# A change to a kernel

A Trainium2 kernel in raw Bass for eight cores. Each change is traced through the code before it is run; then its result is given, and at the end why.

## The inputs

From the reference program:

~~~python
D_MODEL = 1024
BATCH = 1
SEQ = 512
DEPTH = 1
DEC_BATCH = 1
DEC_SEQ = 32
PAST_LEN = 1024
CHUNK = 64
EPS = 1e-6
H_A = 8
Q_LORA = 384
KV_LORA = 256
NOPE = 64
ROPE = 32
V_A = 64
ROPE_THETA = 10000.0
Q_BLOCK = 128
MLA_SCALE = (NOPE + ROPE) ** -0.5
H_B = 8
DH_B = 64
BAND_PREV = 8
BAND = (BAND_PREV + 1) * CHUNK
WINDOW_B = BAND_PREV * CHUNK
REL_CLIP = 256
BAND_SCALE = DH_B ** -0.5
PEER_HEADS = 8
N_KEYS = 128
N_EXPERTS = N_KEYS * N_KEYS
D_KEY = 256
TOPK = 16
PEER_BLOCK = 128
PLE_DIM = 256
IN_SPLITS = (Q_LORA, KV_LORA, ROPE, H_B * DH_B, H_B * DH_B, H_B * DH_B, D_MODEL, D_MODEL)
IN_COLS = sum(IN_SPLITS)
kernel_name = "hybrid_mla_band_peer_stream_step"
_drawn_inputs = setup_inputs
def setup_inputs(seed: int = 0) -> dict:
    key = jax.random.key(seed)
    ks = iter(jax.random.split(key, 40))
    nrm = lambda shape, s=1.0: jax.random.normal(next(ks), shape, jnp.float32) * s
    gain = lambda shape: 1.0 + nrm(shape, 0.05)
    wb = min(WINDOW_B, PAST_LEN)
    return {
        "x_prompt": nrm((BATCH, SEQ, D_MODEL)),
        "x_sample": nrm((DEC_BATCH, DEC_SEQ, D_MODEL)),
        "cache_latent": nrm((DEPTH, DEC_BATCH, PAST_LEN, KV_LORA)),
        "cache_krope": nrm((DEPTH, DEC_BATCH, PAST_LEN, ROPE)),
        "cache_band_k": nrm((DEPTH, DEC_BATCH, wb, H_B, DH_B)),
        "cache_band_v": nrm((DEPTH, DEC_BATCH, wb, H_B, DH_B)),
        "p_prompt": nrm((DEPTH, BATCH, SEQ, PLE_DIM)),
        "p_sample": nrm((DEPTH, DEC_BATCH, DEC_SEQ, PLE_DIM)),
        "g_mix": gain((DEPTH, D_MODEL)),
        "w_in": nrm((DEPTH, D_MODEL, IN_COLS), D_MODEL ** -0.5),
        "g_q_lora": gain((DEPTH, Q_LORA)),
        "g_kv_lora": gain((DEPTH, KV_LORA)),
        "w_uq": nrm((DEPTH, Q_LORA, H_A * (NOPE + ROPE)), Q_LORA ** -0.5),
        "w_uk": nrm((DEPTH, KV_LORA, H_A, NOPE), KV_LORA ** -0.5),
        "w_uv": nrm((DEPTH, KV_LORA, H_A, V_A), KV_LORA ** -0.5),
        "rel_bias": nrm((DEPTH, H_B, 2 * REL_CLIP + 1), 0.1),
        "w_a_proj": nrm((DEPTH, H_A * V_A, D_MODEL), (H_A * V_A) ** -0.5),
        "w_b_proj": nrm((DEPTH, H_B * DH_B, D_MODEL), (H_B * DH_B) ** -0.5),
        "w_out": nrm((DEPTH, D_MODEL, D_MODEL), D_MODEL ** -0.5),
        "g_ffn": gain((DEPTH, D_MODEL)),
        "w_query": nrm((DEPTH, D_MODEL, PEER_HEADS * D_KEY), D_MODEL ** -0.5),
        "sub_keys": nrm((DEPTH, PEER_HEADS, 2, N_KEYS, D_KEY // 2), (D_KEY // 2) ** -0.5),
        "expert_u": nrm((DEPTH, N_EXPERTS, D_MODEL), D_MODEL ** -0.5),
        "expert_v": nrm((DEPTH, N_EXPERTS, D_MODEL), 0.5),
        "g_ple": gain((DEPTH, D_MODEL)),
        "w_ple_gate": nrm((DEPTH, D_MODEL, D_MODEL), D_MODEL ** -0.5),
        "w_ple_proj": nrm((DEPTH, PLE_DIM, D_MODEL), PLE_DIM ** -0.5),
        "g_final": gain((D_MODEL,)),
    }
def setup_inputs(seed=0):
    import zlib
    import numpy as np
    out = dict(_drawn_inputs(seed))
    spreads = {}
    factors = {'g_q_lora': 4.268, 'rel_bias': 3.13, 'g_ple': 6.317}
    for name, (base, spread) in spreads.items():
        noise = np.random.default_rng([zlib.crc32(name.encode()), seed]).standard_normal(out[name].shape)
        drawn = base * np.exp(spread * noise) if base else spread * noise
        out[name] = __import__('jax').numpy.asarray(drawn.astype(out[name].dtype))
    for name, factor in factors.items():
        out[name] = (out[name] * factor).astype(out[name].dtype)
    return out
~~~

## The kernel

This version passes the check below. Parts that the changes do not touch are left out, as marked.

~~~python
from contextlib import ExitStack
import numpy as np
import concourse.bass as bass
from concourse import mybir
F32 = mybir.dt.float32
F32R = mybir.dt.float32r
U32 = mybir.dt.uint32
ALU = mybir.AluOpType
ACT = mybir.ActivationFunctionType
AXX = mybir.AxisListType.X
AXXY = mybir.AxisListType.XY
CORES = 8
P = 128
D = 1024
KD = D // P
SEQ, SAMP, PAST = 512, 32, 1024
T = SEQ + SAMP
H2 = T // 2
CH = SEQ // CORES
OS = SAMP // CORES
R = CH + OS
OWN = SEQ - CH
QL, KVL, NOPE, ROPE = 384, 256, 64, 32
HEADS, PAIRS = 8, 4
NQ, NC = QL // P, KVL // P
LATW = KVL + 2 * ROPE
LATU = KVL + ROPE
LATQ = LATU // 4
MLA_SCALE = float(NOPE + ROPE) ** -0.5
BAND_SCALE = 0.125
WIN = 512
# ... lines 32 to 36 left out
REMOVED = -3e38
EPS = 1e-6
TT = 5
KB = PAST // P + 1
NK = 128
TOPK = 16
BUFS = 6
SLOTS, SLOT = 5, 4096
# ... lines 45 to 59 stand in the diff
GATE_PARTS = (slice(0, 352), slice(352, HALF))
# ... lines 61 to 66 stand in the diff
def pair_of(u):
    return u if u < SAMPLE_UNIT else u - 1
def schedule():
# ... lines 70 to 77 left out
    for u, first, end in ((1, 0, 8), (2, 10, 19), (3, 19, 28), (4, 30, 44)):
        for j in range(ROUTE_PARTS):
            beside[first + j * (end - first) // ROUTE_PARTS].append(("part", u, j))
    first = items.index((SAMPLE_UNIT + 1, 0))
# ... lines 82 to 94 left out
def accumulate(nc, out, pairs):
    n = len(pairs)
    for j, (lhs, rhs) in enumerate(pairs):
        last = nc.tensor.matmul(out, lhs, rhs, start=j == 0, stop=j == n - 1)
    return last
def layer(nc, d):
    with ExitStack() as outer:
        named = {}
        def S(name):
            if name not in named:
                named[name] = outer.enter_context(nc.semaphore(name))
            return named[name]
        def sb(c, name, shape, dtype=F32):
            return c.enter_context(nc.sbuf_tensor(name, shape, dtype))
        ps = outer.enter_context(nc.psum_tensor("banks", [P, 8, 512], F32))
        with ExitStack() as c:
            ring = sb(c, "ring", [P, SLOTS, SLOT])
        ring_low = sb(outer, "ring_low", [P, SLOTS, SLOT], F32R)
        const = sb(outer, "const", [P, C_END])
# ... lines 114 to 118 left out
        with ExitStack() as c:
            h_low = sb(c, "h_low", [P, KD, T], F32R)
            with ExitStack() as first:
# ... lines 122 to 125 left out
                cq_square = sb(first, "cq_square", [P, NQ, R])
                cq_rstd = sb(first, "cq_rstd", [P, R])
                cqT = sb(first, "cqT", [P, NQ, R])
# ... lines 129 to 135 left out
            hn = sb(c, "hn", [P, KD, R])
# ... lines 137 to 141 left out
            lat = sb(c, "lat", [P, TT, LATU])
# ... lines 143 to 170 left out
                oL = sb(late, "oL", [P, NC, HEADS, R])
            def in_place(tile, shape, letters):
                flat = tile.rearrange(f"p {letters} -> p ({letters})") if letters else tile
# ... lines 174 to 181 stand in the diff
            x_square = sb(c, "x_square", [P, KD, R])
            qTS = sb(c, "qTS", [P, 2, HEADS * 36])
            score = sb(c, "score", [P, 2, NK])
            top = sb(c, "top", [P, 2, TOPK])
            at = sb(c, "at", [P, 2, TOPK], U32)
            atf = sb(c, "atf", [P, 2, TOPK])
            cand = sb(c, "cand", [P, TOPK * TOPK])
            best = sb(c, "best", [P, TOPK])
            where = sb(c, "where", [P, TOPK], U32)
            part = sb(c, "part", [P, 2, TOPK], U32)
            partf = sb(c, "partf", [P, 2, TOPK])
            hit = sb(c, "hit", [P, 2, TOPK, TOPK])
            rest, left = hit[:, 0, :, :].rearrange("p (s a) b -> p s (a b)", s=2), hit[:, 1, :, :].rearrange("p a b -> p (a b)")
            pick = sb(c, "pick", [P, 2, TOPK])
            pickf = sb(c, "pickf", [P, TOPK])
            total = sb(c, "total", [P, 2])
            idx = sb(c, "idx", [P, PAIRS + 1, TOPK], U32)
# ... lines 199 to 212 left out
            buf = sb(c, "expert_rows", [P, BUFS, 2 * D])
            rep = sb(c, "hf_rep", [P, D])
            repS = sb(c, "hf_repS", [P, D])
            keys = sb(c, "keys", [P, 2 * HEADS, NK])
            ple_proj = sb(c, "ple_proj", [P, 2, D])
            spread = y_sample[:, :].rearrange("p (c t) -> p c t", c=KD)
            spent = qT[:, :, :, :].rearrange("p j s r -> p (j s r)")
            value2 = hfT[:, :, :].rearrange("p c t -> p (c t)")[:, 0:HALF]
            hpT, gate2 = spent[:, 0:HALF].rearrange("p (c t) -> p c t", c=KD), spent[:, HALF:2 * HALF]
            square2, y2 = buf[:, 0, 0:HALF], gate2
            gate_sample = repS
        def slot_in(name):
            before = [n for n, s in PANELS[1:] if s == SLOT_OF[name]]
            return S(f"slot_in{SLOT_OF[name]}"), 16 * (before.index(name) + 1)
        def panel(name, k, n, first=0):
            return ring[:, SLOT_OF[name], first:first + k * n].rearrange("p (k n) -> p k n", k=k)
        latw = panel("latent", KD, LATU)
        x_in = [panel(name, 2, T, first) for name, first in X_SLOTS]
        uqn, uqr = panel("up", NQ, 512), panel("up", NQ, 512, 1536)
# ... lines 232 to 234 left out
        bias = panel("uv_bias", PAIRS, SEQ, 1024)
        bcK, bcV = panel("band_cache", PAIRS, WIN), panel("band_cache", 4, 512, 2048)
        ple_gate = [panel("ple0", KD, HALF), ple1]
# ... lines 238 to 244 stand in the diff
            return x_in[c // 2][:, c % 2, :]
        def squared(c):
            return square[:, c if c < 2 else 1 + (c - 1) % 3, :]
        B_AT = [(b, slice(j * R, (j + 1) * R)) for b, n in ((2, 4), (3, 2), (4, 2)) for j in range(n)]
        OUT_AT = [(b, slice(j * R, (j + 1) * R)) for b, n in ((6, 4), (7, 2), (0, 1), (1, 1)) for j in range(n)]
        def columns(bank, n, width=R):
# ... lines 251 to 259 left out
        with nc.Block("layer") as block:
            @block.sync
            def _(sp):
                def load(tile, name, sem):
                    sp.dma_start(tile, d[name]).then_inc(S(sem), 16)
                def load_panel(name):
                    before = [n for n, s in PANELS if s == SLOT_OF[name]]
                    if name != before[0]:
                        for sem, value in USED[before[before.index(name) - 1]]:
                            sp.wait_ge(S(sem), value)
                    width = 3072 if name == "uv_bias" else d[name].shape[1]
                    sp.dma_start(ring[:, SLOT_OF[name], 0:width], d[name][:, 0:width]).then_inc(slot_in(name)[0], 16)
                load(gain[:, :], "gains", "gain_in")
                latent_rows = d["latent"].rearrange("p (c n) -> p c n", c=KD)
                for i in range(4):
# ... lines 275 to 282 stand in the diff
                load(gkv[:, :], "gkv", "rope_in")
                sp.wait_ge(S("squared"), KD)
                sp.wait_ge(S("high_ready"), KD)
                sp.wait_ge(S("tail_ready"), KD)
                sp.wait_ge(S("low_ready"), KD)
# ... lines 288 to 291 left out
                sp.dma_start(xT[:, :, :], d["xT"][:, :, OWN:OWN + R]).then_inc(S("tables_in"), 16)
# ... lines 293 to 301 left out
                sp.dma_start(d["o_latent"][CH:R, :], lat[0:OS, 4, 0:KVL]).then_inc(S("own_out"), 16)
                sp.wait_ge(S("krope_ready"), 1)
                sp.dma_start(d["o_krope"][0:CH, :], kr4[CH:P, 3, 0:ROPE]).then_inc(S("own_out"), 16)
                sp.dma_start(d["o_krope"][CH:R, :], kr4[0:OS, 4, 0:ROPE]).then_inc(S("own_out"), 16)
                sp.dma_start(d["o_kept"], d["band_kept"]).then_inc(S("results_out"), 16)
                for name in ("mla_cache", "uv_bias", "band_cache", "a_proj"):
                    load_panel(name)
                sp.wait_ge(S("bandK_in"), 2 * PAIRS)
                sp.dma_start(d["o_bk"], bandK[:, :, OWN:OWN + R]).then_inc(S("own_out"), 16)
                sp.wait_ge(S("bandV_in"), TT + 3)
# ... lines 312 to 329 stand in the diff
                sp.wait_ge(S("y_ready"), 1)
                for n in range(2):
                    sp.dma_start(d["o_y"][0:CH, HALF * n:HALF * (n + 1)], y2[CH * n:CH * (n + 1), :]).then_inc(S("results_out"), 16)
                sp.wait_ge(S("results_out"), 64)
            @block.gpsimd
            def _(pool):
                nc.gpsimd.memset(lat[:, 4, :], 0.0).then_inc(S("pool_step"), 1)
                nc.gpsimd.memset(qbS[:, :], 0.0).then_inc(S("pool_step"), 1)
                pool.wait_ge(S("pool_step"), 2)
                nc.gpsimd.memset(block_of[:, :], 0.0).then_inc(S("pool_step"), 1)
                pool.wait_ge(S("pool_step"), 3)
# ... lines 341 to 344 left out
                pool.wait_ge(S("pool_step"), 8)
                nc.gpsimd.memset(biasS[:, :], 0.0).then_inc(S("pool_step"), 1)
                pool.wait_ge(S("pool_step"), 9)
                pool.wait_ge(S("gain_in"), 16)
                for c in range(KD):
                    pool.wait_ge(S(f"x_in{c // 2}"), 32)
                    nc.gpsimd.tensor_scalar(h_tail[:, c, :], x_of(c)[:, OWN:T], gain[:, G_MIX + c:G_MIX + c + 1], None, ALU.mult
                                            ).then_inc(S("tail_ready"), 1)
                for n, name in ((2, "bk"), (4, "bv")):
# ... lines 354 to 361 stand in the diff
                                        ALU.mult).then_inc(S("pool_step"), 1)
                pool.wait_ge(S("hfT_in"), KD)
                pool.wait_ge(S("own_out"), 16 * 7)
                nc.gpsimd.memset(qTS[:, :, :], 0.0).then_inc(S("pool_step"), 1)
                nc.gpsimd.tensor_copy(spread[:, :, :].rearrange("p c (a t) -> p c a t", t=OS),
                                      hfT[:, :, CH:R].unsqueeze(2).to_broadcast([P, KD, SR, OS])).then_inc(S("pool_step"), 1)
                uv_halves = d["uv"].rearrange("e (h d) -> (e h) d", h=2)
                def gather_half(i, half, sem):
                    nc.gpsimd.indirect_dma_start(buf[:, i % BUFS, D * half:D * (half + 1)], None, uv_halves,
                                                 bass.IndirectOffsetOnAxis(idx_half[:, half, i - whole:i - whole + 1], 0)
                                                 ).then_inc(S(sem), 16)
                whole = len(items) - SPLIT
# ... lines 374 to 380 stand in the diff
                        continue
                    which = idxS[:, k:k + 1] if u == SAMPLE_UNIT else idx[:, u, k:k + 1]
                    nc.gpsimd.indirect_dma_start(buf[:, i % BUFS, :], None, d["uv"],
# ... lines 384 to 387 left out
            def _(pe):
                def await_panel(name):
# ... lines 390 to 395 stand in the diff
                    for t in range(TT - 1):
                        nc.tensor.matmul(ps[:, 2 + t, 0:LATU], h_high[:, c, t * P:(t + 1) * P], lat_high[:, c, :],
                                         start=c == 0, stop=False)
                    pe.wait_ge(S("low_ready"), c + 1)
# ... lines 400 to 423 left out
                def two_tiles(bank, at, w, col, rows, start, stop):
                    for n in range(2):
# ... lines 426 to 460 stand in the diff
                    if t == 0:
                        pe.wait_ge(S("bandK_in"), 2 * PAIRS)
                        pe.wait_ge(S("high_ready"), KD + 4)
                    for c in range(KD):
                        nc.tensor.matmul(out, h_high[:, c, rows], w_high[:, c, :], start=c == 0, stop=False)
# ... lines 466 to 474 stand in the diff
                def sample_values():
                    await_panel("bv")
                    pe.wait_ge(S("bandK_in"), 2 * PAIRS - 1)
                    w = panel("bv", KD, 512)
                    for c in range(KD):
                        for a in range(4):
# ... lines 481 to 496 stand in the diff
                    for a in range(4):
# ... lines 498 to 511 stand in the diff
                for f in range(NC):
                    for j in range(PAIRS):
                        for hh in range(2):
                            r = slice(64 * hh, 64 * hh + 64)
                            last = nc.tensor.matmul(ps[:, (6, 7, 2, 3)[2 * f + hh], j * R:(j + 1) * R],
# ... lines 517 to 527 stand in the diff
                pe.wait_ge(S("qlS_in"), 4)
                for f in range(NC):
                    for t in range(4):
# ... lines 531 to 533 left out
                for f in range(NC):
                    turned(ps[:, 7, f * SAMP:(f + 1) * SAMP], lat[0:SAMP, 4, f * P:(f + 1) * P], SAMP)
                turned(ps[:, 7, NC * SAMP:(NC + 1) * SAMP], kr4[0:SAMP, 4, :], SAMP).then_inc(S("c_turned"), 1)
# ... lines 537 to 548 stand in the diff
                for j in range(PAIRS):
                    two = slice(2 * j, 2 * j + 2)
                    for f in range(NC):
# ... lines 552 to 688 left out
                await_panel("b_proj")
                pe.wait_ge(S("oB_in"), 1)
                pe.wait_ge(S("oBS_in"), 2)
                w = panel("b_proj", PAIRS, D)
                for m in range(KD):
                    for p in range(PAIRS):
# ... lines 695 to 703 stand in the diff
                            pe.wait_ge(S("merged"), 1 + max(0, c // 2 - 1))
                        last = two_tiles(*OUT_AT[m], w[m // 4][:, c, :], (m % 4) * P, mergedT[:, c, :], c == 0, c == KD - 1)
                    if m in (3, 5, 6, 7):
                        last.then_inc(S("out_out"), 1)
                def sample_turned(out, tile):
                    return nc.tensor.transpose(out, tile, const[sr, C_IDENT + CH:C_IDENT + R])
                def rows_in(sample):
                    if not sample:
                        pe.wait_ge(S("x_ready"), 4)
                    for c in range(KD // 2):
                        for n in range(2):
                            if sample:
                                out, rows = ps[sr, 4 + n, c * P:(c + 1) * P], xT[:, 4 * n + c, CH:R]
                            else:
                                out, rows = ps[64 * n:64 * n + 64, 0, c * P:(c + 1) * P], xT[:, 4 * n + c, 0:CH]
# ... lines 719 to 864 left out
            def _(act):
# ... lines 866 to 868 left out
                def done(ins):
                    count[0] += 1
                    ins.then_inc(S("scalar_step"), 1)
                def after():
                    act.wait_ge(S("scalar_step"), count[0])
# ... lines 874 to 883 left out
                for i in range(4):
                    act.wait_ge(S(f"x_in{i}"), 32)
                    for c in (2 * i, 2 * i + 1):
                        nc.scalar.activation(h_high[:, c, :], x_of(c), ACT.Copy, scale=gain[:, G_MIX + c:G_MIX + c + 1]
                                             ).then_inc(S("high_ready"), 1)
                        if c % 2 == 0 and c > 0:
                            nc.scalar.activation(lat_high[:, c:c + 2, :], latw[:, c:c + 2, :], ACT.Copy
                                                 ).then_inc(S("lat_high_ready"), 1)
                    for c in (2 * i, 2 * i + 1):
# ... lines 893 to 900 stand in the diff
                    root(rstd[:, i, :], ps[:, (0, 7)[i], 0:H2], D, "rooted")
                root(rcol[:, 0:TT], ps[:, 7, 300:300 + TT], D, "rooted")
                act.wait_ge(S("pool_step"), 1)
                act.wait_ge(S("inverted"), 1)
                for t in range(TT):
# ... lines 906 to 909 left out
                    else:
                        for a in range(4):
                            r = slice(32 * a, 32 * a + SAMP)
                            part = nc.scalar.activation(lat[0:SAMP, t, LATQ * a:LATQ * (a + 1)], ps[r, 2 + t, 0:LATQ], ACT.Copy,
# ... lines 914 to 979 left out
                def band_softmax(j):
                    act.wait_ge(*((S("band_peaked"), j + 1) if j < PAIRS else (S("sample_peaked"), 2)))
                    tile, shift, total = ((prob[:, j, :], small[:, 24 + j:25 + j], small[:, 32 + j:33 + j]) if j < PAIRS else
# ... lines 983 to 1078 left out
            def _(dve):
                tensor_tensor, tensor_scalar, tensor_copy = nc.vector.tensor_tensor, nc.vector.tensor_scalar, nc.vector.tensor_copy
                count = [0]
                def done(ins):
                    count[0] += 1
                    ins.then_inc(S("vector_step"), 1)
                def after():
                    dve.wait_ge(S("vector_step"), count[0])
# ... lines 1087 to 1095 left out
                for c in range(KD):
                    dve.wait_ge(S("high_ready"), c + 1)
                    nc.vector.scalar_tensor_tensor(h_low[:, c, :], x_of(c), gain[:, G_MIX + c:G_MIX + c + 1],
                                                   h_high[:, c, :].bitcast(F32), ALU.mult, ALU.subtract
                                                   ).then_inc(S("low_ready"), 1)
                    if c % 2 == 0:
                        dve.wait_ge(S("lat_high_ready" if c > 1 else "lat_first_ready"), max(1, c // 2))
                        tensor_tensor(lat_low[:, c:c + 2, :], latw[:, c:c + 2, :], lat_high[:, c:c + 2, :].bitcast(F32),
                                      ALU.subtract).then_inc(S("lat_low_ready"), 1)
                    if c >= 2:
# ... lines 1106 to 1116 stand in the diff
                                  ).then_inc(S("bandK_in"), 1)
                values_low("bk", 1)
                dve.wait_ge(S("rooted"), 3)
                nc.vector.reciprocal(rcol[:, 0:TT], rcol[:, 0:TT]).then_inc(S("inverted"), 1)
                nc.vector.reciprocal(rstd[:, 1, :], rstd[:, 1, :]).then_inc(S("inverted"), 1)
                dve.wait_ge(S("inverted"), 2)
                dve.wait_ge(S("tail_ready"), KD)
                tensor_tensor(hn[:, :, :], h_tail[:, :, 0:R], rstd[:, 1, OWN - H2:OWN - H2 + R].unsqueeze(1).to_broadcast([P, KD, R]),
                              ALU.mult).then_inc(S("hn_ready"), 1)
# ... lines 1126 to 1136 left out
                half = ROPE // 2
# ... lines 1138 to 1167 left out
                for i in (1, 3):
                    dve.wait_ge(S("qlat_out"), i + 1)
                    for tile, cols, sem in ((qlP, slice(0, CH), "qlP_in"), (qlS, slice(CH, R), "qlS_in")):
# ... lines 1171 to 1174 left out
                dve.wait_ge(S("pool_step"), 2)
                for hh in range(2):
                    r = slice(64 * hh, 64 * hh + 64)
# ... lines 1178 to 1188 stand in the diff
                done(nc.vector.tensor_reduce(same_row[:, 0:SR], const[:, C_IDENT:C_IDENT + P].rearrange("p (a r) -> p r a", a=4),
                                             AXX, ALU.add))
                after()
# ... lines 1192 to 1302 left out
                for n, (first, end) in enumerate(((0, 4), (4, 6), (6, KD))):
                    rows = slice(first, end)
# ... lines 1305 to 1314 left out
                for n, (first, end) in enumerate(((0, 4), (4, 6), (6, 7), (7, KD))):
                    rows = slice(first, end)
                    tensor_tensor(xT[:, rows, :], xT[:, rows, :], columns((6, 7, 0, 1)[n], end - first), ALU.add
                                  ).then_inc(S("x_ready"), 1)
                def sixteen(lists):
# ... lines 1320 to 1330 left out
                    yield
                    after()
                    for value, spare, tops, index in lists:
# ... lines 1334 to 1339 stand in the diff
                    dve.wait_ge(S("score_in"), u + 1)
                    yield from sixteen([(score[r, s, :], rest[r, s, :], top[r, s, :], at[r, s, :]) for s in range(2)])
                    tensor_copy(atf[r], at[r]).then_inc(S("score_free"), 1)
                    done(tensor_tensor(cand[r, :].rearrange("p (a b) -> p a b", a=TOPK),
                                       top[r, 0, :].unsqueeze(2).to_broadcast([n, TOPK, TOPK]),
# ... lines 1345 to 1350 stand in the diff
                    done(tensor_copy(total[r, 1:2], best[r, 0:1]))
                    yield
                    after()
                    done(tensor_copy(partf[r], part[r]))
                    tensor_scalar(best[r, :], best[r, :], total[r, 1:2], None, ALU.subtract).then_inc(S("exp_wanted"), 1)
# ... lines 1356 to 1375 left out
                        tensor_copy(idx[r, u, :], pick[r, 0, :]).then_inc(S("idx_ready"), 1)
# ... lines 1377 to 1498 left out
def kernel(**inputs):
# ... lines 1500 to 1512 left out
    every["cq"] = tiled(w_in[:, :o[1]])
# ... lines 1514 to 1521 left out
    lat = v["cache_latent"][0, 0]
    every["mla_cache"] = np.concatenate([tiled(np.ascontiguousarray(lat.T)), tiled(lat)], 1)
    every["cache_krT"] = np.tile(v["cache_krope"][0, 0].T, (4, 1))
    every["a_proj"], every["b_proj"] = tiled(v["w_a_proj"][0]), tiled(v["w_b_proj"][0])
# ... lines 1526 to 1534 left out
    bk, bv = v["cache_band_k"][0, 0].reshape(WIN, 512), v["cache_band_v"][0, 0].reshape(WIN, 512)
    every["band_cache"] = np.concatenate([tiled(np.ascontiguousarray(bk.T)), tiled(bv)], 1)
# ... lines 1537 to 1541 left out
    const = np.zeros((P, C_END), np.float32)
# ... lines 1543 to 1554 left out
    half = ROPE // 2
# ... lines 1556 to 1563 left out
    for core in range(CORES):
# ... lines 1565 to 1567 left out
        rows = np.concatenate([own, ownS])
# ... lines 1569 to 1588 left out
        m["uv_bias"] = np.concatenate([tiled(v["w_uv"][0].reshape(KVL, HEADS * 64)), bias, biasS], 1)
# ... lines 1590 to 1611 left out
~~~

## The check

Each version is built for the chip and then run in the instruction-level simulator with its race detector on. The run must end, and the outputs must be finite and agree with the reference within bounds. A version can fail by a data race, a semaphore race, a deadlock, NaN or inf, wrong values, a read of memory that it has not written, or a refusal by the build. The simulator fills memory that was never written with NaN and refuses most reads of bytes that still belong to an earlier tile. The race detector takes semaphore waits and drains, with what follows from them, as order. Queue order serves between TensorE's matmuls and transposes, except in the row-tile case below; on another engine it does not order a compute instruction's write after an earlier compute instruction's read, whatever the distance. It also counts as data races, when nothing orders them, two engines on one PSUM bank and 32-partition quadrant, reads included; two matmuls from different row tiles of one tiling mode into one bank and quadrant; and two Pool instructions in which different Q7 cores both read or both write the same 16 partitions, the cores being counted from each operand's start partition. A wait on an engine's compute instruction covers its earlier compute instructions. Most reads of SBUF or PSUM bytes last written under another tensor's name are refused, padding included.

## Change 1, to the kernel above

~~~diff
--- before.py
+++ after.py
@@ -45,15 +45,15 @@
 C_IDENT, C_ONES, C_IOTA, C_PAIR, C_PAIRS, C_EPS, C_END = 0, 128, 256, 272, 400, 404, 405
 G_MIX, G_Q, G_PLE, G_FFN, G_END = 0, 8, 11, 19, 27
 PANELS = [("latent", 1), ("bk", 3), ("cq", 2), ("gate0", 4), ("up", 0), ("gate1", 1), ("bq", 2), ("gate2", 4), ("gate3", 1),
-          ("bv", 0), ("mla_cache", 2), ("uv_bias", 4), ("band_cache", 3), ("a_proj", 1), ("b_proj", 0), ("out0", 2),
-          ("out1", 4), ("query0", 1), ("query1", 3), ("query2", 0), ("query3", 2), ("ple0", 4)]
+          ("bv", 0), ("mla_cache", 2), ("uv_bias", 4), ("band_cache", 3), ("a_proj", 1), ("b_proj", 0), ("out1", 2),
+          ("query0", 4), ("query1", 3), ("query2", 1), ("query3", 0), ("ple0", 2)]
 SLOT_OF = dict(PANELS)
 X_SLOTS = [("up", 0), ("up", 2 * T), ("up", 4 * T), ("latent", KD * LATU)]
 USED = {"latent": [("lat_out", 5), ("squared", KD)], "cq": [("cq_out", 1)], "gate0": [("gate_out", 1)], "up": [("qlat_out", 4)],
         "gate1": [("gate_out", 2)], "bq": [("bq_out", 1)], "gate2": [("gate_out", 3)], "gate3": [("gate_out", 4)],
         "bk": [("bandK_out", 2 * PAIRS)], "bv": [("bandV_out", TT)], "mla_cache": [("sample_mixed", 1)],
         "uv_bias": [("oA_out", 1), ("biased", 5)], "band_cache": [("sample_mixed", 2)], "a_proj": [("a_out", 2)],
-        "b_proj": [("b_out", 3)], "out0": [("out_out", 4)], "out1": [("out_out", 4)], }
+        "b_proj": [("b_out", 3)], "out1": [("out_out", 4)], }
 UNITS = PAIRS + 1
 SAMPLE_UNIT = 2
 HALF = D // 2
@@ -61,6 +61,7 @@
 ROUTE_PARTS = 16
 EXP_PART = 10
 SAMPLE_STEPS = 9
+WARM = 16
 SPLIT = 2
 def picks_of(u):
     return SR * TOPK // P if u == SAMPLE_UNIT else TOPK
@@ -174,8 +175,10 @@
                 return flat[:, 0:shape[0] * shape[1]].rearrange("p (c t) -> p c t", c=shape[0])
             mergedT, xgT = in_place(cT[:, :, :], (KD, R), "f k"), in_place(qlP[:, :, :, :], (KD, R), "f h t")
             oAT, oBT = in_place(mask[:, :], (PAIRS, R), ""), in_place(krT[:, :], (PAIRS, R), "")
+            with ExitStack() as first:
+                w_high = sb(first, "w_high", [P, KD, 512], F32R)
+            out_first = sb(c, "out_first", [P, KD, 512])
             h_high = sb(c, "h_high", [P, KD, T], F32R)
-            w_high = sb(c, "w_high", [P, KD, 512], F32R)
         with ExitStack() as c:
             ple1 = sb(c, "ple1", [P, KD, HALF])
             qT = sb(c, "qT", [P, PAIRS, 2, P])
@@ -238,7 +241,7 @@
         steps = schedule()
         items = [s[1:] for s in steps if s[0] == "pick"]
         sr = slice(CH, R)
-        W_CUT = KD // 2
+        W_CUT, POOL_CUT = KD // 2, KD - 2
         def low(name):
             return ring_low[:, SLOT_OF[name], 0:KD * 512].rearrange("p (k n) -> p k n", k=KD)
         def x_of(c):
@@ -275,8 +278,11 @@
                     sp.dma_start(x_in[i], d["xT"][:, 2 * i:2 * i + 2, :]).then_inc(S(f"x_in{i}"), 16)
                     cut = slice(2 * i, 2 * i + 2)
                     sp.dma_start(latw[:, cut, :], latent_rows[:, cut, 0:LATU]).then_inc(S(f"x_in{i}"), 16)
+                half = W_CUT * 512
+                sp.dma_start(ring[:, SLOT_OF["bk"], 0:half], d["bk"][:, 0:half]).then_inc(S("bk_first_in"), 16)
                 load(const[:, :], "consts", "const_in")
-                for name in ("bk", "cq", "gate0"):
+                sp.dma_start(ring[:, SLOT_OF["bk"], half:2 * half], d["bk"][:, half:2 * half]).then_inc(slot_in("bk")[0], 16)
+                for name in ("cq", "gate0"):
                     load_panel(name)
                 load(rope_k[:, :, :], "rope_k", "rope_in")
                 load(rope_q[:, :], "rope_q", "rope_in")
@@ -312,18 +318,21 @@
                 sp.dma_start(d["o_bv"][0:CH, :], bandV[CH:P, 3, :]).then_inc(S("own_out"), 16)
                 sp.dma_start(d["o_bv"][CH:R, :], bandV[0:OS, 4, :]).then_inc(S("own_out"), 16)
                 load_panel("b_proj")
+                sp.dma_start(out_first[:, :, :].rearrange("p k n -> p (k n)"), d["out0"]).then_inc(S("out_first_in"), 16)
+                load(keys[:, :, :], "keys", "ffn_in")
                 load(ple1[:, :, :], "ple1", "last_in")
-                load(keys[:, :, :], "keys", "ffn_in")
                 load(ple_proj[:, :, :], "ple_proj", "last_in")
-                for name in ("out0", "out1", "query0"):
+                for name in ("out1", "query0"):
                     load_panel(name)
                 sp.wait_ge(S("prob_turned"), 2 * PAIRS)
                 sp.wait_ge(S("own_out"), 16 * 7)
                 load_panel("query1")
+                load_panel("query2")
+                sp.wait_ge(S("query_out"), 1)
                 load(g_fin[:, :], "g_fin", "last_in")
                 load(pT[:, :, :], "pT", "last_in")
                 load(g_fin2[:, :], "g_fin2", "last_in")
-                for name in ("query2", "query3", "ple0"):
+                for name in ("query3", "ple0"):
                     load_panel(name)
                 sp.wait_ge(S("sample_y_ready"), 1)
                 sp.dma_start(d["o_y"][sr, :], y_sample[sr, :]).then_inc(S("results_out"), 16)
@@ -354,8 +363,8 @@
                     pool.wait_ge(S("high_ready"), KD + n)
                     if name == "bv":
                         pool.wait_ge(S("bandV_out"), 1)
-                    nc.gpsimd.tensor_tensor(low(name)[:, W_CUT:KD, :], panel(name, KD, 512)[:, W_CUT:KD, :],
-                                            w_high[:, W_CUT:KD, :].bitcast(F32), ALU.subtract).then_inc(S("tail_ready"), 1)
+                    nc.gpsimd.tensor_tensor(low(name)[:, POOL_CUT:KD, :], panel(name, KD, 512)[:, POOL_CUT:KD, :],
+                                            w_high[:, POOL_CUT:KD, :].bitcast(F32), ALU.subtract).then_inc(S("tail_ready"), 1)
                 pool.wait_ge(S("tables_in"), 16 * 3)
                 pool.wait_ge(S("bandV_out"), TT)
                 nc.gpsimd.tensor_tensor(xgT[:, :, :], xT[:, :, :], gain[:, G_FFN:G_FFN + KD].unsqueeze(2).to_broadcast([P, KD, R]),
@@ -374,7 +383,9 @@
                 for i, (u, k) in enumerate(items):
                     if i >= BUFS:
                         pool.wait_ge(S("expert_used"), i - BUFS + 1)
-                    if k == 0:
+                    if (u, k) == (0, 0):
+                        pool.wait_ge(S("first_idx"), 1)
+                    if k == (8 if u == 0 else 0):
                         pool.wait_ge(S("idx_ready"), u + 1)
                     if i >= whole:
                         gather_half(i, 0, f"expert_in{i % BUFS}")
@@ -390,6 +401,9 @@
                     pe.wait_ge(*slot_in(name))
                 def turned(out, tile, n):
                     return nc.tensor.transpose(out, tile, const[0:n, C_IDENT:C_IDENT + n])
+                pe.wait_ge(S("pool_step"), 1)
+                for _ in range(WARM):
+                    nc.tensor.matmul(ps[:, 1, 0:P], lat[:, 4, 0:P], lat[:, 4, P:2 * P], start=True, stop=True)
                 for c in range(KD):
                     pe.wait_ge(S("lat_high_ready" if c > 1 else "lat_first_ready"), max(1, c // 2))
                     pe.wait_ge(S("high_ready"), c + 1)
@@ -426,35 +440,53 @@
                         last = nc.tensor.matmul(ps[64 * n:64 * n + 64, bank, at], w[:, col + 64 * n:col + 64 * n + 64], rows,
                                                 start=start, stop=stop)
                     return last
+                def column_out(bank, w, rows, m, first=0):
+                    for c in range(rows.shape[1]):
+                        last = two_tiles(bank, slice(m * R, (m + 1) * R), w[:, c, :], first + m * P, rows[:, c, :],
+                                         c == 0, c == rows.shape[1] - 1)
+                    return last
                 def columns_out(bank, w, rows, n, first=0):
                     for m in range(n):
-                        for c in range(rows.shape[1]):
-                            last = two_tiles(bank, slice(m * R, (m + 1) * R), w[:, c, :], first + m * P, rows[:, c, :],
-                                             c == 0, c == rows.shape[1] - 1)
+                        last = column_out(bank, w, rows, m, first)
                     return last
-                def band_keys(i):
-                    if i == 0:
-                        pe.wait_ge(S("high_ready"), KD + 2)
-                    if i == 1:
-                        pe.wait_ge(S("rooted"), 2)
-                    if i >= 2:
-                        pe.wait_ge(S("bandK_in"), i - 1)
+                def band_keys(i, n):
                     b, half = i // 2, i % 2
                     out, f, t = ps[:, 1 - half, 0:H2], slice(b * P, (b + 1) * P), halves(half)
-                    for c in range(KD):
-                        nc.tensor.matmul(out, w_high[:, c, f], h_high[:, c, t], start=c == 0, stop=False)
-                    for c in range(KD):
-                        nc.tensor.matmul(out, w_high[:, c, f], h_low[:, c, t], start=False, stop=False)
-                    for c in range(KD):
-                        if i == 0 and c == 0:
-                            pe.wait_ge(S("low_ready"), KD + 1)
-                        if i == 0 and c == W_CUT:
-                            pe.wait_ge(S("tail_ready"), KD + 1)
-                        last = nc.tensor.matmul(out, low("bk")[:, c, f], h_high[:, c, t], start=False, stop=c == KD - 1)
-                    last.then_inc(S("bandK_out"), 1)
-                def gate_columns(i, bank):
-                    await_panel(f"gate{i}")
-                    columns_out(bank, panel(f"gate{i}", KD, 512), hn, 4).then_inc(S("gate_out"), 1)
+                    if n == 0:
+                        if i == 0:
+                            pe.wait_ge(S("high_ready"), KD + 2)
+                        if i == 1:
+                            pe.wait_ge(S("rooted"), 2)
+                        if i >= 2:
+                            pe.wait_ge(S("bandK_in"), i - 1)
+                        for c in range(KD):
+                            nc.tensor.matmul(out, w_high[:, c, f], h_high[:, c, t], start=c == 0, stop=False)
+                    if n == 1:
+                        for c in range(KD):
+                            nc.tensor.matmul(out, w_high[:, c, f], h_low[:, c, t], start=False, stop=False)
+                    if n == 2:
+                        for c in range(KD):
+                            if i == 0 and c in (0, W_CUT):
+                                pe.wait_ge(S("low_ready"), KD + (1 if c == 0 else 2))
+                            if i == 0 and c == POOL_CUT:
+                                pe.wait_ge(S("tail_ready"), KD + 1)
+                            last = nc.tensor.matmul(out, low("bk")[:, c, f], h_high[:, c, t], start=False, stop=c == KD - 1)
+                        last.then_inc(S("bandK_out"), 1)
+                def keys_beside(i, bank, w, rows, n, between=None):
+                    for m in range(n):
+                        if m < 3:
+                            band_keys(i, m)
+                        if m == 1 and between:
+                            between()
+                        if m == 0:
+                            yield
+                        last = column_out(bank, w, rows, m)
+                    yield last
+                def gate_beside(i, gate, bank, between=None):
+                    by = keys_beside(i, bank, panel(f"gate{gate}", KD, 512), hn, 4, between)
+                    next(by)
+                    await_panel(f"gate{gate}")
+                    next(by).then_inc(S("gate_out"), 1)
                 def band_values(t):
                     rows, out = slice(t * P, (t + 1) * P), ps[:, t % 2, :]
                     pe.wait_ge(S("bandV_in"), 4 + max(0, t - 1))
@@ -466,9 +498,9 @@
                     for c in range(KD):
                         nc.tensor.matmul(out, h_low[:, c, rows], w_high[:, c, :], start=False, stop=False)
                     for c in range(KD):
-                        if t == 0 and c == 0:
-                            pe.wait_ge(S("low_ready"), KD + 2)
-                        if t == 0 and c == W_CUT:
+                        if t == 0 and c in (0, W_CUT):
+                            pe.wait_ge(S("low_ready"), KD + (3 if c == 0 else 4))
+                        if t == 0 and c == POOL_CUT:
                             pe.wait_ge(S("tail_ready"), KD + 2)
                         last = nc.tensor.matmul(out, h_high[:, c, rows], low("bv")[:, c, :], start=False, stop=c == KD - 1)
                     last.then_inc(S("bandV_out"), 1)
@@ -481,16 +513,19 @@
                             last = nc.tensor.matmul(ps[32 * a:32 * a + SAMP, 1, 0:P], h_tail[:, c, SEQ - OWN:T - OWN],
                                                     w[:, c, a * P:(a + 1) * P], start=c == 0, stop=c == KD - 1)
                     last.then_inc(S("bandV_out"), 1)
-                band_keys(0)
-                band_keys(1)
+                for n in range(3):
+                    band_keys(0, n)
+                by = keys_beside(1, 7, panel("cq", KD, QL), hn, NQ)
+                next(by)
                 await_panel("cq")
                 pe.wait_ge(S("hn_ready"), 1)
                 pe.wait_ge(S("rooted"), 3)
-                columns_out(7, panel("cq", KD, QL), hn, NQ).then_inc(S("cq_out"), 1)
-                band_keys(2)
-                pe.wait_ge(S("cq_squared"), 1)
-                accumulate(nc, ps[:, 7, NQ * R:(NQ + 1) * R], [(const[:, C_ONES:C_ONES + P], cq_square[:, m, :]) for m in range(NQ)]
-                           ).then_inc(S("cq_out"), 1)
+                next(by).then_inc(S("cq_out"), 1)
+                def cq_squares():
+                    pe.wait_ge(S("cq_squared"), 1)
+                    accumulate(nc, ps[:, 7, NQ * R:(NQ + 1) * R], [(const[:, C_ONES:C_ONES + P], cq_square[:, m, :]) for m in range(NQ)]
+                               ).then_inc(S("cq_out"), 1)
+                gate_beside(2, 0, 2, cq_squares)
                 pe.wait_ge(S("lat_in"), TT)
                 pe.wait_ge(S("rope_in"), 16 * 3)
                 for i in range(2):
@@ -498,14 +533,13 @@
                         last = nc.tensor.matmul(ps[32 * a:32 * a + ROPE, 6, i * R:(i + 1) * R], rope_q[:, ROPE * i:ROPE * (i + 1)],
                                                 const[0:R, C_IDENT:C_IDENT + R], start=True, stop=True)
                 last.then_inc(S("rope_turned"), 1)
-                band_keys(3)
-                gate_columns(0, 2)
+                by = keys_beside(3, 3, uqn, cqT, PAIRS)
+                next(by)
                 await_panel("up")
                 pe.wait_ge(S("cqT_in"), NQ)
-                columns_out(3, uqn, cqT, PAIRS).then_inc(S("uq_out"), 1)
+                next(by).then_inc(S("uq_out"), 1)
                 columns_out(4, uqr, cqT, 4).then_inc(S("uq_out"), 1)
-                band_keys(4)
-                gate_columns(1, 5)
+                gate_beside(4, 1, 5)
                 pe.wait_ge(S("qnT_in"), 1)
                 pe.wait_ge(S("rope_turned"), 2)
                 pe.wait_ge(S("gate_in"), 1)
@@ -517,11 +551,11 @@
                                                     ukT[r, j, f * P:(f + 1) * P], qnT[r, j, :], start=True, stop=True)
                             if j == PAIRS - 1:
                                 last.then_inc(S("qlat_out"), 1)
-                band_keys(5)
+                by = keys_beside(5, 4, panel("bq", KD, 512), hn, 4)
+                next(by)
                 await_panel("bq")
                 pe.wait_ge(S("qrope_ready"), 1)
-                columns_out(4, panel("bq", KD, 512), hn, 4).then_inc(S("bq_out"), 1)
-                band_keys(6)
+                next(by).then_inc(S("bq_out"), 1)
                 pe.wait_ge(S("latent_ready"), TT)
                 pe.wait_ge(S("gate_in"), 2)
                 pe.wait_ge(S("qlP_in"), 4)
@@ -537,12 +571,11 @@
                 for t in range(4):
                     last = turned(ps[:, 2, t * P:(t + 1) * P], kr4[:, t, :], P)
                 last.then_inc(S("c_turned"), 1)
-                gate_columns(2, 3)
-                band_keys(7)
-                sample_values()
+                gate_beside(6, 2, 3)
                 pe.wait_ge(S("qbT_in"), 1)
                 pe.wait_ge(S("qbS_in"), 2)
-                gate_columns(3, 4)
+                gate_beside(7, 3, 4)
+                sample_values()
                 MLA_BANK = (5, 6, 7, 2)
                 pe.wait_ge(S("cT_in"), 3)
                 pe.wait_ge(S("cTs_in"), 2)
@@ -695,9 +728,9 @@
                         last = two_tiles(*B_AT[m], w[:, p, :], m * P, oBT[:, p, :], p == 0, p == PAIRS - 1)
                     if m in (3, 5, 7):
                         last.then_inc(S("b_out"), 1)
-                await_panel("out0")
+                pe.wait_ge(S("out_first_in"), 16)
                 await_panel("out1")
-                w = [panel(f"out{n}", KD, 512) for n in range(2)]
+                w = [out_first, panel("out1", KD, 512)]
                 for m in range(KD):
                     for c in range(KD):
                         if m == 0 and c in (0, 4, 6):
@@ -893,8 +926,8 @@
                         if c >= 4:
                             act.wait_ge(S("squares_added"), c - 3)
                         nc.scalar.activation(squared(c), x_of(c), ACT.Square).then_inc(S("squared"), 1)
-                act.wait_ge(*slot_in("bk"))
                 for cut in (slice(0, W_CUT), slice(W_CUT, KD)):
+                    act.wait_ge(*((S("bk_first_in"), 16) if cut.start == 0 else slot_in("bk")))
                     nc.scalar.activation(w_high[:, cut, :], panel("bk", KD, 512)[:, cut, :], ACT.Copy).then_inc(S("high_ready"), 1)
                 for n, i in enumerate((1, 0)):
                     act.wait_ge(S("summed"), n + 1)
@@ -1106,11 +1139,12 @@
                         add_square(c - 1)
                 add_square(KD - 1)
                 def values_low(name, n):
-                    dve.wait_ge(S("high_ready"), KD + n)
                     if name == "bv":
                         dve.wait_ge(S("bandV_out"), 1)
-                    tensor_tensor(low(name)[:, 0:W_CUT, :], panel(name, KD, 512)[:, 0:W_CUT, :], w_high[:, 0:W_CUT, :].bitcast(F32),
-                                  ALU.subtract).then_inc(S("low_ready"), 1)
+                    for m, cut in enumerate((slice(0, W_CUT), slice(W_CUT, POOL_CUT))):
+                        dve.wait_ge(S("high_ready"), KD + n + m)
+                        tensor_tensor(low(name)[:, cut, :], panel(name, KD, 512)[:, cut, :], w_high[:, cut, :].bitcast(F32),
+                                      ALU.subtract).then_inc(S("low_ready"), 1)
                 def band_key(i):
                     dve.wait_ge(S("bandK_out"), i + 1)
                     tensor_tensor(bandK[:, i // 2, halves(i % 2)], ps[:, 1 - i % 2, 0:H2], rstd[:, i % 2, :], ALU.mult
@@ -1178,11 +1212,11 @@
                     tensor_scalar(qbS[r, :].rearrange("p (a x) -> p a x", x=40)[:, :, OS * hh:OS * (hh + 1)],
                                   ps[r, 4, 0:PAIRS * R].rearrange("p (a t) -> p a t", a=PAIRS)[:, :, CH:R], BAND_SCALE, None, ALU.mult
                                   ).then_inc(S("qbS_in"), 1)
-                band_key(6)
                 dve.wait_ge(S("c_turned"), 3)
                 dve.wait_ge(S("tables_in"), 16 * 3)
                 tensor_copy(cTs[:, :, :], columns(7, NC, SAMP)).then_inc(S("cTs_in"), 1)
                 tensor_copy(krS[:, PAST:MLAK], ps[:, 7, NC * SAMP:(NC + 1) * SAMP]).then_inc(S("cTs_in"), 1)
+                band_key(6)
                 band_key(7)
                 values_low("bv", 3)
                 dve.wait_ge(S("const_in"), 16)
@@ -1334,6 +1368,54 @@
                         done(nc.vector.max_index(index[:, 8:16], tops[:, 8:16], spare))
                     yield
                     after()
+                def eight(first):
+                    ks = slice(first, first + 8)
+                    done(tensor_scalar(part[:, 0, ks], where[:, ks], 4, None, ALU.logical_shift_right))
+                    done(tensor_scalar(part[:, 1, ks], where[:, ks], TOPK - 1, None, ALU.bitwise_and))
+                    after()
+                    done(tensor_copy(partf[:, :, ks], part[:, :, ks]))
+                    yield
+                    after()
+                    done(tensor_tensor(hit[:, :, ks, :], partf[:, :, ks].unsqueeze(3).to_broadcast([P, 2, 8, TOPK]),
+                                       const[:, C_IOTA:C_IOTA + TOPK].unsqueeze(1).unsqueeze(1).to_broadcast([P, 2, 8, TOPK]),
+                                       ALU.is_equal))
+                    dve.wait_ge(S("score_free"), 1)
+                    after()
+                    done(tensor_tensor(hit[:, :, ks, :], hit[:, :, ks, :], atf[:, :, :].unsqueeze(2).to_broadcast([P, 2, 8, TOPK]),
+                                       ALU.mult))
+                    yield
+                    after()
+                    done(nc.vector.tensor_reduce(pick[:, :, ks], hit[:, :, ks, :], AXX, ALU.add))
+                    yield
+                    after()
+                    done(nc.vector.scalar_tensor_tensor(pick[:, 0, ks], pick[:, 0, ks], float(NK), pick[:, 1, ks], ALU.mult, ALU.add))
+                    after()
+                    tensor_copy(idx[:, 0, ks], pick[:, 0, ks]).then_inc(S("first_idx" if first == 0 else "idx_ready"), 1)
+                def by_eights():
+                    done(nc.vector.max(best[:, 0:8], cand[:, :]))
+                    after()
+                    done(nc.vector.max_index(where[:, 0:8], best[:, 0:8], cand[:, :]))
+                    after()
+                    yield from eight(0)
+                    yield
+                    done(nc.vector.match_replace(left[:, :], best[:, 0:8], cand[:, :], REMOVED))
+                    after()
+                    done(nc.vector.max(best[:, 8:16], left[:, :]))
+                    done(tensor_copy(total[:, 1:2], best[:, 0:1]))
+                    yield
+                    after()
+                    done(nc.vector.max_index(where[:, 8:16], best[:, 8:16], left[:, :]))
+                    after()
+                    tensor_scalar(best[:, :], best[:, :], total[:, 1:2], None, ALU.subtract).then_inc(S("exp_wanted"), 1)
+                    yield
+                    after()
+                    yield from eight(8)
+                    yield
+                    dve.wait_ge(S("exp_done"), 1)
+                    done(nc.vector.reciprocal(total[:, 0:1], total[:, 0:1]))
+                    after()
+                    done(tensor_scalar(g[:, 0, :], pickf[:, :], total[:, 0:1], None, ALU.mult))
+                    yield
                 def route(u):
                     n = routed_rows(u)
                     r = slice(0, n)
@@ -1345,6 +1427,9 @@
                                        top[r, 1, :].unsqueeze(1).to_broadcast([n, TOPK, TOPK]), ALU.add))
                     yield
                     after()
+                    if u == 0:
+                        yield from by_eights()
+                        return
                     yield from sixteen([(cand[r, :], left[r, :], best[r, :], where[r, :])])
                     done(tensor_scalar(part[r, 0, :], where[r, :], 4, None, ALU.logical_shift_right))
                     done(tensor_scalar(part[r, 1, :], where[r, :], TOPK - 1, None, ALU.bitwise_and))
~~~

### Trace

**Step 1, the diff in order.**
- PANELS/USED: out0 leaves the ring. out1 moves to slot 2, query0 to 4, query2 to 1, query3 to 0, ple0 to 2.
- WARM = 16.
- w_high goes into a short scope, and out_first takes its bytes, now ahead of h_high.
- POOL_CUT = 6.
- SP: bk comes in two halves (bk_first_in, slot_in3). out_first is loaded after b_proj, keys before ple1, query2 earlier, and a query_out wait is added.
- Pool subtracts only chunks 6 and 7. The first gathers wait on first_idx, and k == 8 of unit 0 waits on idx_ready.
- PE: warm matmuls on bank 1. Band keys are split in three and interleaved with the cq, gate, up and bq columns. Gate 0 to bank 2 moves earlier, and sample_values goes behind gate 3.
- Out projection reads out_first.
- ACT waits per half of bk. DVE values_low is cut in two, and band_key(6) moves.
- DVE routes unit 0 by eights.

**Step 2, ring slots.** Slot 2 holds cq, bq, mla_cache, out1, ple0. out1 waits `sample_mixed` 1 and ple0 waits `out_out` 4. Slot 4 ends uv_bias, query0, with waits `oA_out` 1 and `biased` 5. Slot 1 ends a_proj, query2, with wait `a_out` 2. Slot 0 ends b_proj, query3, with wait `b_out` 3. Slot 3 ends band_cache, query1. Every reuse keeps the wait that USED supplies.

**Step 3, warm matmuls.** They read lat[:, 4, 0:128] and lat[:, 4, 128:256]. Pool's first memset covers all 288 columns and gives pool_step 1. The output is bank 1, where PE later starts band_keys(0) with start=True. The later ACT write to lat[0:SAMP, 4] follows PE's lat output, which comes behind these reads. That closes it.

**Step 4, bk halves.** half = 2048 columns. The first half gives bk_first_in 16, the second gives slot_in3 16, which is slot_in("bk"). ACT waits for each in turn, giving high_ready 9 and 10. DVE m = 0 waits 9 and takes chunks 0–3; m = 1 waits 10 and takes 4–5, giving low_ready 9 and 10. Pool waits 10 and takes 6–7, giving tail_ready 9. PE waits low_ready 9 at c = 0, 10 at c = 4, and tail_ready 9 at c = 6. For bv the numbers are high_ready 11 and 12, low_ready 11 and 12, tail_ready 10. All agree.

**Step 5, sample_values behind gate 3.** It writes bank 1 after bandK_in 7, which means key 6 has left bank 1. band_keys(7) uses bank 0, and band_values(0) waits bandK_in 8. DVE waits c_turned 3 before band_key(6). PE gives c_turned before gate_beside(6, 2, 3), whose key wait is only bandK_in 5. No cycle is seen there.

**Step 6, the interleave at key 2.** Does each gate still find its bank free? The latent product is `ps[:, 2 + t, 0:LATU]`, so tile t = 0 is in bank 2, t = 1 in bank 3, and so on. ACT evacuates these in `for t in range(TT)`, reading bank 2 + t (`ps[r, 2 + t, 0:LATQ]` for the last), after `inverted` 1.

The old order was band_keys(2), the cq squares, `pe.wait_ge(S("lat_in"), TT)`, the rope turns, band_keys(3), and only then gate_columns(0, 2). Bank 2 was written behind lat_in 5.

The new order is:
- next(by), giving cq_out;
- `gate_beside(2, 0, 2, cq_squares)`;
- `pe.wait_ge(S("lat_in"), TT)`.

By hand, gate_beside(2, 0, 2) runs m = 0: band_keys(2, 0) waits bandK_in ≥ 1 and writes bank 1. Then comes the yield and await_panel("gate0"), a DMA semaphore. Then column_out(2, w, hn, 0) writes bank 2, columns 0–67, in all four quadrants with start=True. The cq_squares wait comes only at m = 1, after that write.

**Step 7, does an earlier wait of PE cover ACT's read of bank 2?** Before that write PE has passed rooted 3, hn_ready 1, slot_in of cq and gate0, and bandK_in 1.
- rooted 3 is raised by `root(rcol...)`, which is before the latent loop in ACT's program.
- hn_ready comes from DVE after `inverted` 2 and `tail_ready` 8. Neither depends on a latent read.
- gate0's load waits for no earlier slot user, since gate0 is the first in slot 4.
- bandK_in 1 comes from DVE's band_key(0), which by its printed lines waits only bandK_out 1. Its call site is left out, among lines that might wait for lat_in; nothing printed shows that.

ACT's loop may start only after `inverted` 1, which is itself raised just before hn_ready's predecessors. So PE and ACT reach bank 2 on separate branches. The PSUM page says a collision is judged by bank and quadrant, a PE write against a ScalarE read included. The new write would also destroy the tile 0 latent if it came first.

**Step 8, out_first's bytes.** w_high's last readers are PE's band_values, evacuated by bandV_in 8, which SP waits for first. That part is ordered. Before h_high stands a closed scope named late (`oL = sb(late, ...)`), and out_first now takes the first address after it closes. oL's scope may therefore share bytes with out_first, which is filled before attention ends and read after it. The scope's opening and sizes are left out, so this remains open and is not counted as certain.

**Step 9, eights.** For unit 0, first_idx 1 gates k = 0–7 and idx_ready 1 gates k = 8. Each part waits on after() before its dependent read. total[:, 1:2] is written before the subtraction, with after() between. exp_wanted and exp_done keep their counts of one. pickf is written nowhere in the new printed lines; ACT's part is left out and may write it. The match_replace writes `left` (hit[:, 1]) after eight(0) has reduced hit, with after() between. Its bytes then feed max and max_index, and eight(8) rewrites hit[:, :, 8:16] only after max_index is waited for.

**Step 10, weighing.** The firmest finding is the early gate 0 write to bank 2, moved ahead of `lat_in` TT with no printed wait replacing it. It occurs early in the run, before out_first or routing. A hidden DVE wait ahead of band_key(0) could still order it. The possible out_first overlap would also appear as unordered accesses. The forecast is a data race.

Verdict before the run: it fails with a data race (chance of passing: 27 in 100).

### Result

The version failed with a data race.

~~~text
PsumBankConflict: PSUM bank conflict (core 0): PE WRITE(banks) and the earlier Activation READ(banks) both use PSUM bank 2, partitions 0-31, and nothing orders them: the earlier instruction is Activation instruction #26 and engine PE is only synchronized with Activation instructions through #25.
Prior Instruction I-2716 : ACT Activation wait:S[lat_out]>=1 out=[dt.float32@lat_set:[[1440, 128], [1, 288]]] in=[dt.float32@banks_set+1024:[[4096, 128], [1, 288]], 0, dt.float32@rcol_set:[[8, 128], [1, 1]], 0] func=ActivationFunctionType.Copy  update:S[lat_in]++1
Current Instruction I-773 :  PE Matmult wait:S[slot_in4]>=16 out=[dt.float32@banks_set+1024:[[4096, 64], [1, 68]]] in=[dt.float32@hn_set:[[544, 128], [1, 68]], dt.float32@ring_set+16384:[[20480, 128], [1, 64]]] start_tensor_calc=True stop_tensor_calc=False tile_size=(128, 64) tile_position=(0, 0) 
~~~

## Trying a fix

Step 6 found this: PE's I-773 is gate 0's first matmul into bank 2, and Activation #26, I-2716, still reads latent tile 0 there. PE is synchronized only through #25. The repair needs `lat_in` 1, that read's own count, between `await_panel` and gate 0's first column.

~~~diff
--- before.py
+++ after.py
@@ -487,4 +487,6 @@
                     next(by)
                     await_panel(f"gate{gate}")
+                    if gate == 0:
+                        pe.wait_ge(S("lat_in"), 1)
                     next(by).then_inc(S("gate_out"), 1)
                 def band_values(t):
~~~

The first `lat_in` count comes from the tile 0 read itself, so gate 0 then writes bank 2 behind it. The later wait for `TT` still guards banks 3 to 6, and the printed latent loop needs `pool_step` 1, `inverted` 1 and `lat_out`, which shows no cycle. Two risks remain: left-out DVE order against the split keys, and `out_first` sharing bytes with the scope of `oL`. Passing is likelier than not. Chance of passing: 77 in 100.

The patched version failed with a data race.

~~~text
RaceCondition: Single-core race (core 0)
WRITE(out_first) without proper synchronization with prior op WRITE(probT) which is Activation instruction #74, but this WRITE is only synchronized with Activation instructions through #73. The current op is SDMA packets on HWDGE queue of SP (qSPDynamicHW) engines 0,1,2,3,4,5,6,7,8,9,10,11,12,13,14,15 (#44 on engine 0).
Prior Instruction I-2804 : ACT Activation wait:S[prob_turned]>=1 out=[dt.float32@probT_set:[[2048, 128], [512, 4], [1, 128]]] in=[dt.float32@banks_set+2560:[[4096, 128], [1, 512]], 0, 1, 0] func=ActivationFunctionType.Copy  update:S[probT_even_in]++1
Current Instruction I-115 :  SP DMACopy out=[dt.float32@out_first_set:[[4096, 128], [1, 4096]]] in=[dt.float32@in_out0_set:[[4096, 128], [1, 4096]]] queue=qSPDynamicHW mode=Copy oob_is_err=True cce_op=AluOpType.bypass single_packet=False ant_dge_precooked=True  update:S[out_first_in]+=16
~~~

### A second try, on top of the first

The first fault is gone; another that it hid now shows. SP's I-115 fills `out_first` straight after `load_panel("b_proj")`. Activation #74, I-2804, writes `probT` at shared bytes, and SP is ordered only through #73. The change put `out_first` at bytes that the band attention still uses: closing the scope of `w_high` before allocating `out_first` returns those bytes, likely the ones where the scope of `oL` also lies. `b_proj` waits only for `bandV_out`, before attention ends, so the load could also destroy probabilities not yet read. It must follow every attention use. `b_out` 1 supplies that: PE raises it behind `oB_in` 1 and `oBS_in` 2. The load must still precede SP's `query_out` wait, since the queries need the output projection. Moving the tile instead would rest on left-out sizes.

~~~diff
--- before.py
+++ after.py
@@ -319,5 +319,4 @@
                 sp.dma_start(d["o_bv"][CH:R, :], bandV[0:OS, 4, :]).then_inc(S("own_out"), 16)
                 load_panel("b_proj")
-                sp.dma_start(out_first[:, :, :].rearrange("p k n -> p (k n)"), d["out0"]).then_inc(S("out_first_in"), 16)
                 load(keys[:, :, :], "keys", "ffn_in")
                 load(ple1[:, :, :], "ple1", "last_in")
@@ -329,4 +328,6 @@
                 load_panel("query1")
                 load_panel("query2")
+                sp.wait_ge(S("b_out"), 1)
+                sp.dma_start(out_first[:, :, :].rearrange("p k n -> p (k n)"), d["out0"]).then_inc(S("out_first_in"), 16)
                 sp.wait_ge(S("query_out"), 1)
                 load(g_fin[:, :], "g_fin", "last_in")
~~~

`b_out` 1 stands behind all attention outputs, so the writer and the readers of `probT` come before the load. PE reaches `b_out` without `out_first`, and the load stays ahead of the `query_out` wait, so no cycle shows. `b_out` keeps its total of 3. The risks are an early tile of the next scope sharing bytes with `out_first`, and a hidden fault in the routing by eights. Passing is likelier than not. Chance of passing: 72 in 100.

The patched version passed the check.

The run confirms that `lat_in` 1 and `b_out` 1 give the order the simulator asks for; the patched version was not run on a chip. The patch cures both faults, but `out_first` no longer loads during attention, and `b_out` 1 may be later than needed. "It must follow every attention use" is too wide: only uses of the shared bytes bind. That `b_out` 1 follows "all attention outputs" rests partly on left-out lines.

## Why change 1 failed

Before the change `gate_columns(0, 2)` stood behind `pe.wait_ge(S("lat_in"), TT)`, so every latent read had ended when gate 0 wrote. The Trainium skill's PSUM page gives the rule: two engines on one bank and quadrant, a read included, need an order; the hardware does not stall, but raises an error and gives wrong read data. The matmul could also overwrite latents not yet copied, so the values on a chip could be wrong too (not run).

The second fault is in SBUF. A tile placed in bytes that a closed scope returned may be filled only behind the earlier uses of the tiles that share them, and their later uses must come behind its own. Before the change `out0` went to ring slot 2 behind `sample_mixed` 1, and ring bytes are not shared with attention tiles. On a chip an early DMA could overwrite probabilities, or the copy could spoil the weights (not run).

The trace in hindsight. Step 6 found the moved write, and step 7 followed several waits of PE back.

The first message settles the open call site of `band_key(0)`: whatever the left-out lines hold, it gave PE no order behind the latent read.

Step 8 left the bytes of `out_first` open. The second run showed that the doubt was sound: they overlap an attention tile, named `probT`; whether `oL` shares them too is not shown.

Step 9's doubt about who writes `pickf` rested on left-out lines. The patched version leaves the routing lines as they were and passes, so the doubt is settled for the simulator only.

To carry over. When matmuls are moved earlier to interleave them with other work, list the waits they jump over. For each output bank, check that a remaining wait still covers the last access by any other engine to the quadrants written, above all the last read by the engine that empties it. When a tile moves into the bytes of a closed scope, check that its first write waits for every earlier use of the tiles that share them, and that their later uses wait for its last use.
